# Transformer stack: delta-rule recurrence, dilated attention, gated MLP, sliding-window attention

A Trainium2 kernel in Tile, and a series of changes to it. Each change is traced through the code, then its result is given.

Weights arrive as pieces in a fixed order, are split into high and low float32r parts, and `mm` multiplies them with split activations in three products per K block into the two `pd` banks, from which an evacuation function reads. Between matmuls `tick` advances generator lanes: `rw_front`, `rw_inv` and `rw_back` compute the recurrence per head pair and sequence half, and `lane_a` runs attention in blocks. Working tiles of 1024 and 512 columns come from the pools `S4` and `S2`, each under a single tag. `f4` limits how many `S4` tiles the recurrence takes, with `inv_need` set aside for the triangular inverse. Tile orders the engines by data dependencies and grants slots in first-write order.

## The inputs

The reference program's inputs, by name, type and shape:

~~~text
x: float32 [1, 1024, 1024]
pre_norm_gain: float32 [1, 1024]
w_in: float32 [1, 1024, 9344]
rel_bias: float32 [32, 24]
rwkv_shift_mix: float32 [1, 1664]
rwkv_w0: float32 [1, 512]
rwkv_w_up: float32 [1, 64, 512]
rwkv_a0: float32 [1, 512]
rwkv_a_up: float32 [1, 64, 512]
rwkv_k_k: float32 [1, 512]
rwkv_k_a: float32 [1, 512]
rwkv_r_k: float32 [1, 8, 64]
rwkv_ln_w: float32 [1, 512]
rwkv_ln_b: float32 [1, 512]
w_up_attn: float32 [1, 512, 1024]
w_up_rwkv: float32 [1, 512, 1024]
w_out: float32 [1, 1024, 1024]
post_norm_gain: float32 [1, 1024]
a_w_in_2: float32 [1, 1024, 6144]
a_ln_g_2: float32 [1, 2048]
a_ln_b_2: float32 [1, 2048]
a_w_s_2: float32 [1, 8, 128, 128]
a_b_s_2: float32 [1, 8, 128]
a_w_out_2: float32 [1, 2048, 1024]
a_pre_g_2: float32 [1, 1024]
a_post_g_2: float32 [1, 1024]
kv_norm_g_2: float32 [1024]
w_k_2: float32 [1024, 256]
w_v_2: float32 [1024, 256]
b_w_in_2: float32 [1, 1024, 2048]
b_sinks_2: float32 [1, 16]
b_w_out_2: float32 [1, 1024, 1024]
b_pre_g_2: float32 [1, 1024]
b_post_g_2: float32 [1, 1024]
~~~

## The kernel

This version passes the check below. Parts that the changes do not touch are left out, as marked.

~~~python
import math
from contextlib import ExitStack
import numpy as np
import concourse.bass as bass
import concourse.tile as tile
from concourse import mybir
F32 = mybir.dt.float32
F32R = mybir.dt.float32r
I32 = mybir.dt.int32
AF = mybir.ActivationFunctionType
ALU = mybir.AluOpType
AX = mybir.AxisListType
PSUM = bass.MemoryType.PSUM
DRAM = bass.MemoryType.DRAM
T = 1024
D = 1024
NEG = -1.0e30
DECAY = 0.5 * math.exp(-0.5)
DILATIONS = (1, 4, 16)
STEPS = 128
NG_LATE = 4
C_ID, C_TRI, C_MASK, C_ONES, C_I2, C_HS, C_CAU, C_IB = 0, 128, 256, 384, 512, 576, 640, 768
C_END = 1024
def t5_bucket(dist):
    d = np.maximum(np.asarray(dist), 0)
    ratio = np.log(np.maximum(d, 1).astype(np.float32) / 16) / np.float32(math.log(2048 / 16))
    large = 16 + (ratio * 16).astype(np.int32)
    large = np.minimum(large, 31)
    return np.where(d < 16, d, large).astype(np.int32)
def shape_constants():
    p = np.arange(128)[:, None]
    c = np.arange(128)[None, :]
    k1 = np.zeros((128, C_END), np.float32)
    k1[:, C_ID:C_ID + 128] = p == c
    k1[:, C_TRI:C_TRI + 128] = (p // 64 == c // 64) & (p <= c)
    k1[:, C_MASK:C_MASK + 64] = (p % 64) < np.arange(64)[None, :]
    k1[:, C_MASK + 64:C_MASK + 128] = (p % 64) <= np.arange(64)[None, :]
    k1[:, C_ONES:C_ONES + 128] = p // 64 == c // 64
    k1[:, C_I2:C_I2 + 64] = (p % 64) == np.arange(64)[None, :]
    k1[:, C_HS:C_HS + 2] = p // 64 == np.arange(2)[None, :]
    k1[:, C_CAU:C_CAU + 128] = p <= c
    cols = np.arange(256)[None, :]
    k1[:, C_IB:C_END] = cols % 32 == 4 * (cols // 32) + p % 32 // 8
    one_hot = np.zeros((33, 3, 256), np.float32)
    rel = 191 - np.arange(256)
    valid = (rel >= 0) & (rel <= STEPS)
    for g, dil in enumerate(DILATIONS):
        b = t5_bucket(np.maximum(rel, 0) * dil)
        one_hot[b[valid], g, np.where(valid)[0]] = 1.0
        one_hot[32, g, ~valid] = 1.0
    dist = 128 + (np.arange(128)[:, None] % 64) - np.arange(192)[None, :]
    ok = (dist >= 0) & (dist < 128)
    swa = np.zeros((128, 2, 192), np.float32)
    swa[:, 0] = np.where(ok, dist, 0)
    swa[:, 1] = np.where(ok, 0.0, NEG)
    slopes = np.array([2.0 ** (-8.0 * (h + 1) / 16) for h in range(16)], np.float32)
    sl = np.zeros((128, 8), np.float32)
    for pr in range(8):
        sl[:64, pr] = -slopes[2 * pr]
        sl[64:, pr] = -slopes[2 * pr + 1]
    return {"const_a": k1, "const_hot": one_hot, "const_swa": swa, "const_slope": sl}
class Lane:
    def __init__(self, wait=2):
        self.gens = []
        self.wait = wait
        self.left = 0
    def add(self, g):
        self.gens.append(g)
    def tick(self):
        if self.left > 0:
            self.left -= 1
            return
        w = self.step()
        self.left = (w or self.wait) - 1
    def step(self):
        while self.gens:
            try:
                return next(self.gens[0]) or self.wait
            except StopIteration:
                self.gens.pop(0)
        return 0
class Core:
    def __init__(self, tc, I, out):
        self.tc, self.nc, self.I, self.out = tc, tc.nc, I, out
        self.lanes = []
        self.jit = None
        self.ticks = 0
    def s2(self, name, dtype=F32, parts=128):
        t = self.S2.tile([parts, 512], dtype, tag="s2", name=name)
        return t
    def s4(self, name, dtype=F32, parts=128):
        t = self.S4.tile([parts, 1024], dtype, tag="s4", name=name)
        return t
    def bank(self, name="pb"):
        t = self.pb.tile([128, 512], F32, tag="b", name=name)
        return t
    def tick(self):
        self.ticks += 1
        if self.ticks % 2 == 0:
            self.w_step()
        for ln in list(self.lanes):
            ln.tick()
        if self.jit is not None:
            self.jit()
    def drain(self, *lanes):
        while any(ln.gens for ln in lanes):
            for ln in lanes:
                ln.step()
    NRAW = 2
    def w_setup(self, pieces):
        self.pieces = pieces
        self.wr, self.wh = {}, {}
        self.w_dma, self.w_split, self.w_half = 0, 0, 0
        self.w_live = {}
        self.w_cap = {"f": 2, "t": 4, "u": 3}
# ... lines 116 to 151 left out
    def w_can_load(self):
        return self.w_dma < len(self.pieces) and self.w_dma - self.NRAW < self.w_split
    def w_can_split(self):
        if self.w_split >= self.w_dma:
            return False
        kind = self.pieces[self.w_split][1]
        return self.w_half > 0 or self.w_live.get(kind, 0) < self.w_cap[kind]
    def w_step(self):
        while self.w_can_load():
            self.w_load()
        if self.w_can_split():
            self.w_split_half()
# ... lines 164 to 171 left out
        def at(k):
            s = slice((k % m) * b, (k % m) * b + b)
            return his[k // m][:, s], los[k // m][:, s]
        return at
    def w_free(self, i):
        del self.wh[i]
        self.w_live[self.pieces[i][1]] -= 1
    def mm(self, ps, KT, op, after=None):
        nc = self.nc
        n, last = 0, 3 * KT - 1
        for k in range(KT):
            lh, ll, rh, rl = op(k)
            for a, b in ((lh, rh), (lh, rl), (ll, rh)):
                nc.tensor.matmul(ps, lhsT=a, rhs=b, start=(n == 0), stop=(n == last))
                n += 1
                if n % 4 == 0 and n <= last:
                    self.tick()
            if after is not None:
                after(k)
    def group(self, i, act, KT, half, evac, off=0):
        w = self.w_get(i)
        ps = self.pd.tile([128, 512], F32, tag="pd", name="pd")
        def op(k):
            wh, wl = w(k)
            ah, al = act(k, half)
            return wh[:, off:off + 128], wl[:, off:off + 128], ah, al
        self.mm(ps, KT, op)
        evac(ps, half)
        self.tick()
    def group_t(self, i0, act, KT, tt, evac, after=None, free=False):
        ps = self.pd.tile([128, 512], F32, tag="pd", name="pd")
        def op(k):
            wh, wl = self.w_get(i0 + k // 2)(k % 2)
            ah, al = act(k, tt)
            return ah, al, wh, wl
        def aft(k):
            if free and k % 2:
                self.w_free(i0 + k // 2)
            if after is not None:
                after(k)
        self.mm(ps, KT, op, aft)
        evac(ps, tt)
        self.tick()
    def rsqrt(self, pool, x, n=3):
        nc = self.nc
        shp = list(x.shape)
        y = pool.tile(shp, F32, tag="nt_0", name="nt_0")
        nc.vector.tensor_scalar(out=y.bitcast(I32), in0=x.bitcast(I32), scalar1=-0.5, scalar2=1597463007.0,
                                op0=ALU.mult, op1=ALU.add)
        for _ in range(n):
            a = pool.tile(shp, F32, tag="nt_a", name="nt_a")
            nc.vector.tensor_tensor(out=a, in0=y, in1=y, op=ALU.mult)
            b = pool.tile(shp, F32, tag="nt_b", name="nt_b")
            nc.vector.scalar_tensor_tensor(out=b, in0=a, scalar=-0.5, in1=x, op0=ALU.mult, op1=ALU.mult)
            y2 = pool.tile(shp, F32, tag="nt_y", name="nt_y")
            nc.vector.scalar_tensor_tensor(out=y2, in0=b, scalar=1.5, in1=y, op0=ALU.add, op1=ALU.mult)
            y = y2
        return y
    def rms(self, ss):
        ms = self.sm.tile(list(ss.shape), F32, tag="ms", name="ms")
        self.nc.vector.tensor_scalar(out=ms, in0=ss, scalar1=1.0 / D, scalar2=1e-6, op0=ALU.mult, op1=ALU.add)
        return self.rsqrt(self.sm, ms)
    def a8(self, name, dtype=F32R):
        t = self.A.tile([128, 4, 512], dtype, tag="a8", name=name)
        return t
    @staticmethod
    def act_views(hi, lo):
        def f(k, half):
            return hi[half, k // 4][:, k % 4, :], lo[half, k // 4][:, k % 4, :]
        def t(k, tt):
            s = slice((tt % 4) * 128, (tt % 4) * 128 + 128)
            return hi[tt // 4, k // 4][:, k % 4, s], lo[tt // 4, k // 4][:, k % 4, s]
        return f, t
# ... lines 245 to 254 left out
            pv = ps.rearrange("p (k t) -> p k t", k=4)
            hi, lo = Ahi[half, q][:, :, c0:c0 + 128], Alo[half, q][:, :, c0:c0 + 128]
            nc.scalar.activation(out=hi, in_=pv, func=AF.Copy)
            nc.vector.tensor_tensor(out=lo, in0=pv, in1=hi.bitcast(F32), op=ALU.subtract)
            yield 2
class Rwkv(Core):
    S4_LIM = 12
    def load_params(self):
        nc, I = self.nc, self.I
        def col(name, n):
            t = self.const.tile([128, n], F32, name="p_" + name)
            src = I[name]
            if name == "rwkv_r_k":
                src = src.rearrange("o h d -> o (h d)")
            nc.sync.dma_start(t, src.rearrange("o (c p) -> p (o c)", p=128))
            return t
        def fix(name, src, a, b):
            t = self.const.tile([128, src.shape[1]], F32, name=name)
            nc.gpsimd.tensor_scalar(out=t, in0=src, scalar1=a, scalar2=b, op0=ALU.mult, op1=ALU.add)
            return t
        self.mix = col("rwkv_shift_mix", 13)
        self.k_k = col("rwkv_k_k", 4)
        self.r_k = col("rwkv_r_k", 4)
        self.ln_w = col("rwkv_ln_w", 4)
        self.ln_b = col("rwkv_ln_b", 4)
        k_a = col("rwkv_k_a", 4)
        a0 = col("rwkv_a0", 4)
        self.omix = fix("omix", self.mix, -1.0, 1.0)
        self.c1 = fix("c1", k_a, 0.5, 0.0)
        self.c2 = fix("c2", k_a, -0.5, 1.0)
        self.ha0 = fix("ha0", a0, 0.5, 0.0)
    def rw_setup(self):
# ... lines 287 to 290 left out
        self.w0 = self.s2("w0")
        nc.sync.dma_start(self.w0, I["rwkv_w0"].to_broadcast([128, 512]))
        self.TT = []
        self.KS = []
        for i in range(2):
            t = self.s2("TT")
            self.TT.append(t.rearrange("p (n t) -> p n t", t=64))
            nc.gpsimd.memset(t, 0.0)
            ks = self.const.tile([128, 4, 2, 2], F32, name=f"KS{i}")
            self.KS.append(ks)
            nc.gpsimd.memset(ks, 1.0)
        g = self.s4("GAM")
        self.GAM = g[:, 0:520].rearrange("p (c t) -> p c t", t=65)
        nc.gpsimd.memset(g[:, 0:520], 1.0)
        self.low = self.s4("low")
        self.OR = self.dram.tile([4, 128, T], F32, name="OR")
        self.rw_pairs = {}
        self.rw_done = set()
        self.n4 = 0
        self.inv_need = 0
        self.lane_f, self.lane_i, self.lane_b = Lane(2), Lane(1), Lane(2)
    def rw_lanes(self):
        return [self.lane_b, self.lane_i, self.lane_f]
    def rw_pump(self, cond):
        while not cond():
            for ln in self.rw_lanes():
                ln.step()
    def rw_add(self, p):
        self.lane_f.add(self.rw_front(p, 0))
        self.lane_f.add(self.rw_front(p, 1))
    def f4(self, name):
        while self.n4 + self.inv_need >= self.S4_LIM:
            yield 1
        self.n4 += 1
        t = self.s4(name)
        return t
    def shift_evac(self, dst, mcol, after=None):
        nc = self.nc
        carry = self.sm.tile([128, 1], F32, tag="carry", name="carry")
        def evac(ps, half):
            s = slice(512 * half, 512 * half + 512)
            m, om = self.mix[:, mcol:mcol + 1], self.omix[:, mcol:mcol + 1]
            A = self.s2("shA")
            nc.scalar.activation(out=A, in_=ps, func=AF.Copy, scale=m)
            nc.vector.scalar_tensor_tensor(out=dst[:, 512 * half + 1:512 * half + 512], in0=ps[:, 1:512], scalar=om,
                                           in1=A[:, 0:511], op0=ALU.mult, op1=ALU.add)
            x = 512 * half
            if half == 0:
                nc.vector.tensor_scalar(out=dst[:, x:x + 1], in0=ps[:, 0:1], scalar1=om, scalar2=None, op0=ALU.mult)
                nc.vector.tensor_copy(out=carry, in_=A[:, 511:512])
            else:
                nc.vector.scalar_tensor_tensor(out=dst[:, x:x + 1], in0=ps[:, 0:1], scalar=om, in1=carry,
                                               op0=ALU.mult, op1=ALU.add)
            if after is not None:
                after(s)
        return evac
    def rw_front(self, p, hf):
        nc = self.nc
        u = 2 * p + hf
        par = u % 2
        r, k, v = [t[:, 512 * hf:512 * hf + 512] for t in self.rw_pairs[p]]
        pcol = slice(p, p + 1)
        pp = self.bank
        GAM, KS, TT = self.GAM, self.KS[par], self.TT[par]
        K = self.K
        ps1 = pp()
        for j in range(4):
            t0 = 512 * hf + 128 * j
            nc.tensor.matmul(ps1[:, 128 * j:128 * j + 128], lhsT=self.low[0:64, t0:t0 + 128],
                             rhs=self.up[0:64, 128 * p:128 * p + 128], start=True, stop=True)
        th = self.s2("th")
        nc.vector.tensor_tensor(out=th.rearrange("p (a b) -> p a b", b=128), in0=ps1.rearrange("p (a b) -> p a b", b=128),
                                in1=self.w0[:, 128 * p:128 * p + 128].unsqueeze(1).to_broadcast([128, 4, 128]), op=ALU.add)
        nc.scalar.activation(out=th, in_=th, func=AF.Tanh, scale=0.5)
        nc.vector.tensor_scalar(out=th, in0=th, scalar1=1.0, scalar2=None, op0=ALU.add)
        yield
        ps2 = pp()
        nc.tensor.matmul(ps2, lhsT=self.up[64:128, 128 * p:128 * p + 128],
                         rhs=self.low[64:128, 512 * hf:512 * hf + 512], start=True, stop=True)
        ta = self.s2("ta")
        nc.scalar.activation(out=ta, in_=ps2, func=AF.Tanh, scale=0.5, bias=self.ha0[:, pcol])
        sq = self.s2("sq")
        nc.scalar.activation(out=sq, in_=k, func=AF.Square, scale=self.k_k[:, pcol])
        kp = self.s2("kp")
        nc.vector.tensor_scalar(out=kp, in0=ta, scalar1=self.c1[:, pcol], scalar2=self.c2[:, pcol],
                                op0=ALU.mult, op1=ALU.add)
        nc.vector.tensor_tensor(out=kp, in0=kp, in1=k, op=ALU.mult)
        yield
        ARt = yield from self.f4("AR")
        AR = ARt.rearrange("p (c a e t) -> p c a e t", a=2, e=2, t=64)
        BKt = yield from self.f4("BK")
        BK = BKt.rearrange("p (c x) -> p c x", x=256)
        ps3 = pp()
        for j in range(4):
            nc.tensor.matmul(ps3[:, 128 * j:128 * j + 128], lhsT=th[:, 128 * j:128 * j + 128],
                             rhs=K[:, C_TRI:C_TRI + 128], start=True, stop=True)
        gam = GAM[:, :, 1:65]
        v3 = lambda t: t.rearrange("p (c t) -> p c t", t=64)
        ce = lambda t: t.rearrange("p (c e t) -> p c e t", e=2, t=64)
        kq = self.s2("kq")
        nc.gpsimd.tensor_scalar(out=kq, in0=k, scalar1=self.k_k[:, pcol], scalar2=None, op0=ALU.mult)
        nc.scalar.activation(out=gam, in_=v3(ps3), func=AF.Exp, scale=-DECAY)
        gC = self.sm.tile([128, 8], F32, tag="gC", name="gC", bufs=4)
        nc.gpsimd.tensor_copy(out=gC, in_=GAM[:, :, 64])
        ig = self.s2("ig")
        nc.scalar.activation(out=ig, in_=ps3, func=AF.Exp, scale=DECAY)
# ... lines 397 to 400 left out
        nc.vector.scalar_tensor_tensor(out=BK[:, :, 64:192], in0=x128(ta), scalar=1.0, in1=x128(t1),
                                       op0=ALU.add, op1=ALU.mult)
        yield 1
        nc.vector.tensor_tensor(out=BK.rearrange("p c (s t) -> p c s t", t=64)[:, :, 0:4:3, :],
                                in0=ce(kp), in1=ce(ig), op=ALU.mult)
        nc.vector.tensor_tensor(out=AR[:, :, 1], in0=ce(r), in1=gam.rearrange("p (c e) t -> p c e t", e=2), op=ALU.mult)
        rk = self.s2("rk")
        nc.vector.scalar_tensor_tensor(out=rk, in0=r, scalar=self.r_k[:, pcol], in1=kp, op0=ALU.mult, op1=ALU.mult)
        ps4 = pp()
        for c in range(8):
            o = 0 if c % 2 else 64
            nc.tensor.matmul(ps4[o:o + 64, 2 * c:2 * c + 2], lhsT=sq[:, 64 * c:64 * c + 64],
                             rhs=K[:, C_HS:C_HS + 2], start=True, stop=True)
        n2 = ps4[:, 0:16].rearrange("p (c e h) -> p c e h", e=2, h=2)
        for e in range(2):
            o = 0 if e else 64
            km = self.sm.tile([128, 4, 2], F32, tag="km", name="km")
            nc.vector.tensor_scalar(out=km[o:o + 64], in0=n2[o:o + 64, :, e, :], scalar1=1e-24, scalar2=None, op0=ALU.max)
            kr = self.sm.tile([128, 4, 2], F32, tag="kr", name="kr")
# ... lines 420 to 422 left out
        ps5 = pp()
        nc.tensor.matmul(ps5, lhsT=K[:, C_ONES:C_ONES + 128], rhs=rk, start=True, stop=True)
        bv = self.s2("bv")
        nc.vector.tensor_tensor(out=bv, in0=ps5, in1=v, op=ALU.mult)
# ... lines 427 to 429 left out
        UV = UVt.rearrange("p (c e h d) -> p c e h d", c=4, e=2, h=2)
# ... lines 431 to 435 left out
        nc.scalar.activation(out=UV[64:128, :, 1], in_=p7[64:128], func=AF.Copy)
        if hf == 1:
            self.rw_done.add(("v", p))
        yield
# ... lines 440 to 444 left out
        BS = BSt.rearrange("p (c e h d) -> p c e h d", c=4, e=2, h=2)
        for q in range(2):
# ... lines 447 to 452 left out
            nc.vector.tensor_tensor(out=BS[:, 2 * q:2 * q + 2], in0=ps8.rearrange("p (c e h d) -> p c e h d", c=2, e=2, h=2),
                                    in1=KS[:, 2 * q:2 * q + 2].unsqueeze(4).to_broadcast([128, 2, 2, 2, 64]), op=ALU.mult)
            yield
        GAt = yield from self.f4("GmA")
        GRt = yield from self.f4("GmR")
        GA_ = GAt.rearrange("p (e c h t) -> p e c h t", e=2, c=4, h=2)
        GR_ = GRt.rearrange("p (e c h t) -> p e c h t", e=2, c=4, h=2)
        for h in range(2):
            hs = slice(64 * h, 64 * h + 64)
            mk = []
            for a in range(2):
                m_ = self.s2("mk")
                nc.gpsimd.tensor_tensor(out=m_.rearrange("p (c t) -> p c t", t=64),
                                        in0=KS.rearrange("p c e h -> p (c e) h")[:, :, h:h + 1].to_broadcast([128, 8, 64]),
                                        in1=K[:, C_MASK + 64 * a:C_MASK + 64 * a + 64].unsqueeze(1).to_broadcast([128, 8, 64]),
                                        op=ALU.mult)
                mk.append(m_.rearrange("p (c e t) -> p c e t", e=2, t=64))
            for q in range(2):
                ps9 = pp()
# ... lines 472 to 475 left out
                p9 = ps9.rearrange("p (c e a t) -> p c e a t", c=2, e=2, a=2)
                for a, dst in enumerate((GA_, GR_)):
                    nc.vector.tensor_tensor(out=dst.rearrange("p e c h t -> p c e h t")[:, 2 * q:2 * q + 2, :, h, :],
                                            in0=p9[:, :, :, a, :], in1=mk[a][:, 2 * q:2 * q + 2], op=ALU.mult)
                yield
        self.n4 -= 1
        self.inv_need = 1
        d = dict(GA=GA_, GR=GR_, W1=W1, UV=UV, BS=BS, AR=AR, bv=bv, gC=gC)
        self.lane_i.add(self.rw_inv(p, hf, d))
        Gv = GA_.rearrange("p e c h t -> p c e h t")
        ps10 = pp()
        p10 = ps10.rearrange("p (c h d) -> p c h d", c=4, h=2)
        for c in range(4):
# ... lines 489 to 491 left out
                    nc.tensor.matmul(p10[o:o + 64, c, h, :], lhsT=Gv[o:o + 64, c, e, h, 0:64], rhs=UV[o:o + 64, c, e, h, :],
                                     start=True, stop=True)
        nc.scalar.activation(out=W1[:, :, :, 0:64], in_=p10, func=AF.Copy)
        yield
    def rw_inv(self, p, hf, d):
        nc = self.nc
        TT = self.TT[hf]
        GA_ = d["GA"]
        Gt = self.s2("Gd")
        Gd = Gt[:, 0:256].rearrange("p (n t) -> p n t", t=32)
        TN = Gt[:, 256:512].rearrange("p (n t) -> p n t", t=32)
        for e in range(2):
            for b in range(2):
                o = (0 if e else 64) + 32 * b
                src = GA_[o:o + 32, e].rearrange("p c h t -> p (c h) t")[:, :, 32 * b:32 * b + 32]
                if e:
                    nc.gpsimd.tensor_copy(out=Gd[o:o + 32], in_=src)
                else:
                    nc.scalar.copy(out=Gd[o:o + 32], in_=src)
        Xt = self.s2("X")
        X = Xt[:, 0:256].rearrange("p (a b) -> p a b", b=32)
        nc.gpsimd.tensor_copy(out=Xt[:, 0:256], in_=self.K[:, C_IB:C_END])
        yield 2
        Ut = self.s4("UC")
        U = Ut.rearrange("p (a b) -> p a b", b=32)
        nc.vector.transpose(out=U, in_=Gd.rearrange("p n t -> p t n").unsqueeze(2).to_broadcast([128, 32, 4, 8]))
        yield 1
        for j in range(31, 0, -1):
            b0 = j // 4
            w = 8 - b0
            x0 = 256 + 80 * (j % 2)
            tv = Xt[:, x0:x0 + w * j].rearrange("p (a b) -> p a b", b=j)
            nc.vector.tensor_tensor(out=tv, in0=U[:, j:j + 1, 0:j].to_broadcast([128, w, j]),
                                    in1=X[:, b0:8, j:j + 1].to_broadcast([128, w, j]), op=ALU.mult)
            nc.vector.tensor_tensor(out=X[:, b0:8, 0:j], in0=X[:, b0:8, 0:j], in1=tv, op=ALU.add)
            if j % 2 == 0:
                yield 1
        self.inv_need = 0
        for o in (0, 32, 64, 96):
            x = o ^ 64
            nc.vector.transpose(out=TT[x:x + 32, :, o % 64:o % 64 + 32].rearrange("p n (b q) -> p b q n", q=4), in_=X[o:o + 32])
        for o in (0, 64):
            nc.vector.transpose(out=TN[o:o + 32], in_=TT[o ^ 64:(o ^ 64) + 32, :, 0:32])
        d["TN"] = TN.rearrange("p (c h) t -> p c h t", h=2)
        yield 3
        self.lane_b.add(self.rw_back(p, hf, d))
    def rw_back(self, p, hf, d):
        nc = self.nc
        par = hf
        pp = self.bank
        K = self.K
        GA_, GR_, TN, W1, UV, BS, AR, bv, gC = [d[n] for n in ("GA", "GR", "TN", "W1", "UV", "BS", "AR", "bv", "gC")]
        Gv = GA_.rearrange("p e c h t -> p c e h t")
        Rv = GR_.rearrange("p e c h t -> p c e h t")
        TTv = self.TT[par].rearrange("p (c h) t -> p c h t", h=2)
        ps = pp()
        pz = ps[:, 0:256].rearrange("p (c h t) -> p c h t", c=4, h=2)
        for c in range(4):
            for h in range(2):
                for e in range(2):
                    i, o = (0, 96) if e else (64, 32)
                    nc.tensor.matmul(pz[o:o + 32, c, h, :], lhsT=Gv[i:i + 32, c, e, h, 32:64], rhs=TN[i:i + 32, c, h, :],
                                     start=True, stop=True)
        Zt = self.s2("Z")
        Z = Zt[:, 0:256].rearrange("p (c h t) -> p c h t", c=4, h=2)
# ... lines 557 to 561 left out
        for c in range(4):
            for h in range(2):
                for e in range(2):
                    i, o = (96, 64) if e else (32, 0)
                    nc.tensor.matmul(pz[o:o + 32, c, h, :], lhsT=Z[i:i + 32, c, h, :], rhs=TTv[i:i + 32, c, h, 32:64],
                                     start=True, stop=True)
# ... lines 568 to 590 left out
        NT = NTt.rearrange("p (c e t) -> p e c t", e=2, t=64)
# ... lines 592 to 611 left out
        S = self.S
# ... lines 613 to 634 left out
        mu = self.sm.tile([128, 2, 4], F32, tag="gmu", name="gmu")
        for h in range(2):
# ... lines 637 to 646 left out
            sm = self.sm.tile([128, 4], F32, tag="gsum", name="gsum")
# ... lines 648 to 656 left out
        vs = self.sm.tile([128, 4, 2], F32, tag="gvs", name="gvs")
        nc.vector.tensor_reduce(out=vs, in_=ysq, axis=AX.X, op=ALU.add)
        var = self.sm.tile([128, 4, 2], F32, tag="gvar", name="gvar")
# ... lines 660 to 671 left out
class Attn(Rwkv):
    def att_setup(self):
        self.pipe, self.depth = [], 1
        self.att_O = {}
        self.SD = self.dram.tile([4, 3, 2, 2, T], F32, name="SD")
        self.WD = self.dram.tile([4, 3, 2, T], F32, name="WD")
        self.OA = self.dram.tile([4, 128, T], F32, name="OA")
        self.lane_a, self.lane_m = Lane(2), Lane(4)
    def att_bias(self):
# ... lines 681 to 683 left out
        F = self.s4("Fb")
# ... lines 685 to 688 left out
        FD = self.FD = self.dram.tile([3, 8, 64, 256], F32, name="FD")
# ... lines 690 to 711 left out
    def perm(t, dil):
        return t.rearrange("p (r l) -> p l r", r=dil)
    def att_evac(self, dst, dil, scale):
        nc = self.nc
        def evac(ps, half):
            n = 512 // dil
            if dil == 1:
                o, i = dst[:, 512 * half:512 * half + 512], ps
            else:
                o = self.perm(dst, dil)[:, n * half:n * half + n, :]
                i = ps.rearrange("p (l r) -> p l r", r=dil)
            if half == 0 or scale is not None:
                nc.scalar.activation(out=o, in_=i, func=AF.Copy, scale=1.0 if scale is None else scale)
            else:
                nc.vector.tensor_copy(out=o, in_=i)
        return evac
    def att_v(self, u):
        nc = self.nc
        Vt = self.s4("V")
        V = Vt.rearrange("p (i c) -> p i c", i=8)
# ... lines 732 to 743 left out
    def att_A(self, u, b):
        nc = self.nc
        q, k, BT = u["q"], u["k"], u["bias"]
        L = u["L"]
# ... lines 748 to 760 left out
        ST = u["ST"]
# ... lines 762 to 772 left out
        if "nsink" in u:
            es = self.sm.tile([128, 2], F32, tag="es", name="es", bufs=3)
            nc.scalar.activation(out=es, in_=ST[:, 0, 2 * b:2 * b + 2], func=AF.Exp, bias=u["sink"])
            nc.vector.tensor_tensor(out=es, in0=es, in1=ST[:, 1, 2 * b:2 * b + 2], op=ALU.add)
            rd = self.sm.tile([128, 2], F32, tag="rd", name="rd", bufs=3)
# ... lines 778 to 781 left out
    def att_B(self, it):
# ... lines 783 to 785 left out
        PT = self.s2("PT")
# ... lines 787 to 844 left out
    def att_begin(self):
        while self.lane_i.gens or self.lane_b.gens:
            yield 1
        self.att_bias_load()
        yield 6
    def att_unit(self, u):
        if "bias" not in u:
            u["bias"] = self.BT[u["g"]][:, u["p"], :]
        t = self.sm.tile([128, 32], F32, tag="ST", name="ST", bufs=3)
        u["STt"] = t
        u["ST"] = t.rearrange("p (m s) -> p m s", m=2)
        for b in range(8):
            if len(self.pipe) > self.depth:
                self.att_C(self.pipe.pop(0))
            if len(self.pipe) >= self.depth:
                self.att_B(self.pipe[-self.depth])
                yield
            self.pipe.append(self.att_A(u, b))
            yield
    def att_flush(self):
        while self.pipe:
            rest = [it for it in self.pipe if "PT" not in it]
            if rest:
                self.att_B(rest[0])
                yield
            self.att_C(self.pipe.pop(0))
            yield
    def att_merge(self, p):
# ... lines 873 to 877 left out
        SD = self.SD[p]
# ... lines 879 to 905 left out
        nc.vector.reciprocal(out=rd, in_=ws[:, 0])
        nc.vector.tensor_tensor(out=w, in0=w, in1=rd.unsqueeze(1).to_broadcast([16, 3, 128]), op=ALU.mult)
        nc.sync.dma_start(self.WD[p].rearrange("g h (b x) -> (h b) g x", b=8), w)
        yield 4
        O = self.att_O.pop(p)
        for g in range(3):
            Wb = self.s4("Wb")
            for h in range(2):
                nc.sync.dma_start(Wb[64 * h:64 * h + 64, :], self.WD[p, g, h:h + 1, :].to_broadcast([64, T]))
            yield 4
            dil = DILATIONS[g]
            if g == 0:
                nc.gpsimd.tensor_tensor(out=O[0], in0=O[0], in1=Wb, op=ALU.mult)
            else:
                wv = Wb.rearrange("p (l r) -> p l r", r=dil)
                nc.gpsimd.tensor_tensor(out=wv, in0=self.perm(O[g], dil), in1=wv, op=ALU.mult)
                nc.gpsimd.tensor_tensor(out=O[0], in0=O[0], in1=Wb, op=ALU.add)
            yield 3
        nc.sync.dma_start(self.OA[p], O[0])
        self.att_done.add(p)
        yield
class Kernel(Attn):
    def setup(self, es):
        tc, nc, I = self.tc, self.nc, self.I
        P = lambda n, b, **k: es.enter_context(tc.tile_pool(name=n, bufs=b, **k))
        self.dram = P("dram", 1, space=DRAM)
        self.const = P("const", 1)
        self.sm = P("sm", 2)
        self.smg = P("smg", 2)
        self.A = P("A", 8)
        self.S4 = P("S4", 19)
        self.S2 = P("S2", 30)
        self.pd = P("pd", 2, space=PSUM)
        self.pb = P("pb", 6, space=PSUM)
        self.K = self.const.tile([128, C_END], F32, name="K")
        self.ident = self.K[:, C_ID:C_ID + 128]
        dt = lambda name, shape: self.dram.tile(shape, F32, name=name)
        self.SZR, self.SZA = dt("SZR", [4, 128, T]), dt("SZA", [4, 128, T])
# ... lines 944 to 949 left out
    def plan(self):
        I = self.I
# ... lines 952 to 954 left out
        self.first = {}
        def fm(name, view, cols, gain=None):
            self.first[name] = len(pc)
            for c in cols:
                pc.append((view[:, :, c:c + 128], "f", gain))
        def tm(name, view, KT, kind):
            self.first[name] = len(pc)
            n = view.shape[2]
            for c in range(0, n, 512):
                for k in range(0, KT, 2):
                    pc.append((view[:, k:k + 2, c:c + 512], kind, None))
        self.order_g = list(range(57, 57 + NG_LATE))
        zg = list(range(53, 57)) + list(range(36, 40)) + list(range(57 + NG_LATE, 73))
        order = [52]
# ... lines 969 to 993 left out
    def halves(self, name, big):
        if big:
            t = self.s4(name)
            return [t[:, 0:512], t[:, 512:1024]]
        return [self.s2(name), self.s2(name)]
    def bc_row(self, name):
        t = self.s4("row")
        self.nc.sync.dma_start(t, self.I[name].to_broadcast([128, 1024]))
        return t
    def phase0(self):
        nc, I = self.nc, self.I
        xt = {}
        def load(tt):
            t = self.s4("xt")
            nc.sync.dma_start(t, I["x"][0, 128 * tt:128 * tt + 128, :])
            xt[tt] = t
# ... lines 1010 to 1019 left out
        def steps(t0):
            xh = []
            ss = self.sm.tile([128, 2], F32, tag="ss", name="ss")
# ... lines 1023 to 1045 left out
        for t0 in (4, 6):
            self.lane_n.add(steps(t0))
    def ev_g(self, dst):
        nc = self.nc
        def evac(ps, half):
            t = self.s2("gt")
            nc.scalar.activation(out=t, in_=ps, func=AF.Tanh, scale=0.5)
            nc.sync.dma_start(dst[:, 512 * half:512 * half + 512], t)
        return evac
    def phase1(self):
# ... lines 1056 to 1060 left out
        def ev_low():
            def after(s):
                nc.scalar.activation(out=self.low[0:64, s], in_=self.low[0:64, s], func=AF.Tanh)
            return self.shift_evac(self.low, 12, after)
        def ev_z(dst):
            def evac(ps, half):
                t = self.s2("zt")
                nc.scalar.activation(out=t, in_=ps, func=AF.Tanh, scale=0.5)
                nc.vector.scalar_tensor_tensor(out=t, in0=t, scalar=1.0, in1=ps, op0=ALU.add, op1=ALU.mult)
                nc.sync.dma_start(dst[:, 512 * half:512 * half + 512], t)
            return evac
# ... lines 1072 to 1103 left out
    def phase1a(self):
        self.att_setup()
        self.rw_pump(lambda: not self.lane_f.gens)
        self.lane_a.add(self.att_begin())
        self.lanes = self.rw_lanes() + [self.lane_a, self.lane_m]
        act = self.act_f
        i0 = self.first["pa"]
        u = None
        for n, (p, g, c) in enumerate(self.order_a):
            dil = DILATIONS[g]
            if c == 2:
                while len(self.lane_a.gens) > 4:
                    for ln in self.lanes:
                        ln.step()
                u = dict(p=p, g=g, L=T // dil, end=self.att_end1)
            nm = ("q", "k", "vT")[c]
            u[nm] = self.s4(nm)
            ev = self.att_evac(u[nm], dil, 0.125 if c == 0 else None)
            for half in range(2):
                self.group(i0 + n, act, 8, half, ev)
            self.w_free(i0 + n)
            if c == 2:
                self.lane_a.add(self.att_v(u))
            if c == 0:
                self.lane_a.add(self.att_unit(u))
        self.lane_a.add(self.att_flush())
        i0 = self.first["pg"]
        for half in range(2):
            if half:
                self.gate_setup()
            for j, f in enumerate(self.order_g):
                self.group(i0 + len(self.order_g) * half + j, act, 8, half, self.ev_g(self.GT[f - 57]))
                self.w_free(i0 + len(self.order_g) * half + j)
    def gated(self, o, sz, half, dst):
        nc = self.nc
        s = slice(512 * half, 512 * half + 512)
        ld = []
        for pr in range(5):
            if pr < 4:
                a, b = self.s2("oa"), self.s2("ob")
                nc.sync.dma_start(a, o[pr][:, s])
                nc.sync.dma_start(b, sz[pr][:, s])
                ld.append((a, b))
            if pr:
                yield 2
                a, b = ld.pop(0)
                nc.vector.scalar_tensor_tensor(out=a, in0=a, scalar=0.5, in1=b, op0=ALU.mult, op1=ALU.mult)
                self.split(a, *dst(pr - 1))
        yield 1
    def gate_setup(self):
        self.or_h, self.or_l = {}, {}
        self.lane_g = Lane(2)
        self.lanes = self.lanes + [self.lane_g]
        self.lane_g.add(self.gated_or(0))
    def gated_or(self, half):
        h, l = self.a8("or_hi"), self.a8("or_lo")
        self.or_h[half, 0], self.or_l[half, 0] = h, l
        yield from self.gated(self.OR, self.SZR, half, lambda pr: (h[:, pr, :], l[:, pr, :]))
    def split(self, src, hi, lo, scale=None):
        nc = self.nc
        nc.scalar.activation(out=hi, in_=src, func=AF.Copy)
        nc.vector.tensor_tensor(out=lo, in0=src, in1=hi.bitcast(F32), op=ALU.subtract)
    def phase2(self):
        nc = self.nc
        m1 = {}
        gts = {}
        def gate(n):
            if n < 32:
                t = self.s2("gate")
                half, f = n // 8 % 2, n % 8
                nc.sync.dma_start(t, self.GT[f + 8 * (n < 16)][:, 512 * half:512 * half + 512])
                gts[n] = t
        def ev_r(n):
            f = n % 8
            def evac(ps, half):
                if f % 4 == 0:
                    m1[half, f // 4] = self.a8("m1", F32)
                nc.vector.scalar_tensor_tensor(out=m1[half, f // 4][:, f % 4, :], in0=gts.pop(n), scalar=1.0, in1=ps,
                                               op0=ALU.add, op1=ALU.mult)
            return evac
        def ev_a(n):
            f = n % 8
            def evac(ps, half):
                g = gts.pop(n)
                nc.vector.scalar_tensor_tensor(out=g, in0=g, scalar=1.0, in1=ps, op0=ALU.add, op1=ALU.mult)
                m = self.s2("mg")
                nc.gpsimd.tensor_tensor(out=m, in0=g, in1=m1[half, f // 4][:, f % 4, :], op=ALU.add)
                nc.gpsimd.tensor_scalar(out=m, in0=m, scalar1=0.5, scalar2=None, op0=ALU.mult)
                nc.sync.dma_start(self.MG[f][:, 512 * half:512 * half + 512], m)
            return evac
# ... lines 1194 to 1233 left out
    def out_proj(self, name, KT, src, post, xsrc, xdst, nxt, big):
# ... lines 1235 to 1242 left out
        raw, hl = {}, {}
        st = dict(load=0, split=0, used=0, wait=0)
        cap = 2 if big else 5
        def jit_load():
# ... lines 1247 to 1262 left out
        def jit():
            st["wait"] -= 1
            if st["wait"] <= 0 and st["split"] < len(chunks) and st["split"] - st["used"] < cap:
                jit_split()
                st["wait"] = 2
        ss0 = self.const.tile([128, 8], F32, name="ss0_" + name)
        done = set()
# ... lines 1270 to 1276 left out
        def after(k):
            if k % jk == jk - 1:
                st["used"] += 1
        def ev0(ps, tt):
            o = self.s2("o0")
            nc.scalar.activation(out=o, in_=ps, func=AF.Copy)
            nc.sync.dma_start(self.O0[tt], o)
            j = self.s2("junk")
            nc.scalar.activation(out=j, in_=ps, func=AF.Square, accum_out=ss0[:, tt:tt + 1])
# ... lines 1286 to 1293 left out
        def ev1(ps, tt):
            j = self.s2("junk")
            ss = self.sm.tile([128, 1], F32, tag="ss1", name="ss1")
# ... lines 1297 to 1307 left out
        def norm(tt, x):
            yield 2
            xh = self.halves("xh", big)
            sv = self.sm.tile([128, 2], F32, tag="sv", name="sv")
            for h in range(2):
                nc.scalar.activation(out=xh[h], in_=x[h], func=AF.Square, accum_out=sv[:, h:h + 1])
            s1 = self.sm.tile([128, 1], F32, tag="s1", name="s1")
# ... lines 1315 to 1337 left out
    def gmlp_prep(self):
        nc, I = self.nc, self.I
        self.WC = self.s4("WC")
        WC = self.WC.rearrange("p (g t) -> p g t", g=8)
# ... lines 1342 to 1364 left out
        self.hg = self.const.tile([128, 16], F32, name="hg")
# ... lines 1366 to 1368 left out
    def phase3(self):
# ... lines 1370 to 1373 left out
        V = {}
        bst = self.const.tile([128, 8, 4, 6], F32, name="bst")
        def vt(tt, q):
            if (tt, q // 2) not in V:
                V[tt, q // 2] = self.s4("V")
            return V[tt, q // 2][:, 512 * (q % 2):512 * (q % 2) + 512]
        def ln(tt):
            mv = self.sm.tile([128, 2], F32, tag="mv", name="mv")
            nc.vector.bn_aggr(out=mv, in_=bst[:, tt].rearrange("p a b -> p (a b)"))
            var = self.sm.tile([128, 1], F32, tag="lv", name="lv")
# ... lines 1384 to 1395 left out
            def ev(ps, tt, q=q):
                v = vt(tt, q)
                nc.scalar.activation(out=v, in_=ps, func=AF.Gelu_apprx_tanh)
                nc.vector.bn_stats(out=bst[:, tt, q, :], in_=v)
                if q == 3:
                    lane_l.add(ln(tt))
# ... lines 1402 to 1409 left out
        WC = self.WC.rearrange("p (g t) -> p g t", g=8)
        i0 = self.first["a_zu"]
        def spatial(ct, out):
# ... lines 1413 to 1416 left out
            Q = self.s2("Q")
# ... lines 1418 to 1434 left out
            def ev_z(ps, half):
                t = self.s2("tz")
                nc.scalar.activation(out=t, in_=ps, func=AF.Tanh, scale=0.5)
                nc.vector.scalar_tensor_tensor(out=t, in0=t, scalar=1.0, in1=ps, op0=ALU.add, op1=ALU.mult)
                tz[half] = t
# ... lines 1440 to 1462 left out
    def _late(self, lane, ev):
        def f(ps, half):
            self.drain(lane)
            ev(ps, half)
        return f
    def swa_prep(self):
# ... lines 1469 to 1471 left out
        sl = self.const.tile([128, 8], F32, name="slope")
        nc.sync.dma_start(sl, I["const_slope"])
        self.sink = self.const.tile([128, 8], F32, name="sink")
        self.nsink = self.const.tile([128, 8], F32, name="nsink")
# ... lines 1476 to 1489 left out
    def phase4(self):
# ... lines 1491 to 1500 left out
        def ev_k(j):
            def evac(ps, half):
                s = slice(512 * half, 512 * half + 512)
                for a in range(2):
                    src = ps[64 * a:64 * a + 64, :]
                    for b in range(2):
                        if b:
                            nc.vector.tensor_copy(out=K2[2 * j + a][64 * b:64 * b + 64, s], in_=src)
                        else:
                            nc.scalar.copy(out=K2[2 * j + a][64 * b:64 * b + 64, s], in_=src)
            return evac
# ... lines 1512 to 1524 left out
        def end(u, Og):
            self.Oh[u["p"]] = Og
        for p in range(8):
# ... lines 1528 to 1534 left out
            V = us[kv // 2]["V"][0][0]
# ... lines 1536 to 1552 left out
    def run(self):
        with self.tc.manual_schedule(), ExitStack() as es:
            self.setup(es)
            nc, I = self.nc, self.I
            self.kvg = self.const.tile([128, 8], F32, name="kvg")
            self.bpg = self.const.tile([128, 8], F32, name="bpg")
# ... lines 1559 to 1570 left out
INS = ["x", "pre_norm_gain", "w_in", "rel_bias", "rwkv_shift_mix", "rwkv_w0", "rwkv_w_up", "rwkv_a0", "rwkv_a_up",
# ... lines 1572 to 1574 left out
def kernel_body(tc, I, out):
    Kernel(tc, I, out).run()
def kernel(**inputs):
# ... lines 1578 to 1583 left out
    for name, a in values.items():
        arrays[f"in_{name}_dram"] = a
        I[name] = nc.dram_tensor(f"in_{name}_dram", a.shape, mybir.dt.from_np(a.dtype), kind="ExternalInput").ap()
    out = nc.dram_tensor("out_0_dram", (1, T, D), F32, kind="ExternalOutput").ap()
# ... lines 1588 to 1592 left out
~~~

## The check

Each version is built for the chip and then run in the instruction-level simulator with its race detector on. The run must end, and the outputs must be finite and agree with the reference within bounds. A version can fail by a data race (a PSUM bank conflict among them), a semaphore race, a deadlock, NaN or inf, wrong values, a read of memory that it has not written, or a refusal by the build. The simulator fills memory that was never written with NaN and refuses most reads of bytes that still belong to an earlier tile. Tile gives a tile its slot at its first write; tiles of one tag take their slots in the order in which the code first writes them, while other ready work may be reordered; a deadlock over slots is found when the kernel is built.

## Change 1, to the kernel above

~~~diff
--- before.py
+++ after.py
@@ -39,8 +39,6 @@
     k1[:, C_I2:C_I2 + 64] = (p % 64) == np.arange(64)[None, :]
     k1[:, C_HS:C_HS + 2] = p // 64 == np.arange(2)[None, :]
     k1[:, C_CAU:C_CAU + 128] = p <= c
-    cols = np.arange(256)[None, :]
-    k1[:, C_IB:C_END] = cols % 32 == 4 * (cols // 32) + p % 32 // 8
     one_hot = np.zeros((33, 3, 256), np.float32)
     rel = 191 - np.arange(256)
     valid = (rel >= 0) & (rel <= STEPS)
@@ -302,6 +300,9 @@
         g = self.s4("GAM")
         self.GAM = g[:, 0:520].rearrange("p (c t) -> p c t", t=65)
         nc.gpsimd.memset(g[:, 0:520], 1.0)
+        self.Ls = [self.dram.tile([2, 2, 8, 32, 32], F32, name=f"Ls{i}") for i in range(2)]
+        self.Ts = [self.dram.tile([2, 2, 8, 32, 32], F32, name=f"Ts{i}") for i in range(2)]
+        self.Tn = [self.dram.tile([2, 8, 32, 32], F32, name=f"Tn{i}") for i in range(2)]
         self.low = self.s4("low")
         self.OR = self.dram.tile([4, 128, T], F32, name="OR")
         self.rw_pairs = {}
@@ -479,7 +480,12 @@
                                             in0=p9[:, :, :, a, :], in1=mk[a][:, 2 * q:2 * q + 2], op=ALU.mult)
                 yield
         self.n4 -= 1
-        self.inv_need = 1
+        for e in range(2):
+            o = 0 if e else 64
+            for b in range(2):
+                nc.sync.dma_start(self.Ls[par][b, e].rearrange("n j t -> j n t"),
+                                  GA_[o + 32 * b:o + 32 * b + 32, e].rearrange("p c h t -> p (c h) t")[:, :, 32 * b:32 * b + 32])
+        self.inv_need = 2
         d = dict(GA=GA_, GR=GR_, W1=W1, UV=UV, BS=BS, AR=AR, bv=bv, gC=gC)
         self.lane_i.add(self.rw_inv(p, hf, d))
         Gv = GA_.rearrange("p e c h t -> p c e h t")
~~~

The change stops filling the `C_IB` columns of `const_a`, adds DRAM tiles `Ls`, `Ts` and `Tn`, writes blocks of `GA_` to `Ls`, and sets `inv_need` to 2. Two things are to be checked: whether `X` in `rw_inv` still starts from the values its column updates need, and whether `f4` with `inv_need` at 2 still lets every `rw_front` obtain its `S4` tiles.

`k1` begins as `np.zeros((128, C_END), np.float32)`, and the deleted lines put ones where `cols % 32 == 4 * (cols // 32) + p % 32 // 8`, an identity spread over the partitions. Columns 768 to 1023 now stay zero. `rw_inv` still runs `nc.gpsimd.tensor_copy(out=Xt[:, 0:256], in_=self.K[:, C_IB:C_END])`, so `X` starts at zero. Each of the 31 updates adds `U[:, j:j + 1, 0:j]` times `X[:, b0:8, j:j + 1]`, a product with zero, so `X` ends at zero. The transposes carry zeros into the diagonal blocks of `TT` and into `TN`, and the `pz` matmuls with `rhs=TN[i:i + 32, c, h, :]` give zero too. An inverse that must have a unit diagonal is empty.

`f4` waits while `self.n4 + self.inv_need >= self.S4_LIM`, so 2 admits one tile fewer than 1. `rw_inv` takes `UC` through `self.s4`, outside that gate, and reaches `self.inv_need = 0` without waiting for a front, after which `f4` opens again. The added DMAs only read `GA_`. The kernel ends with finite, wrong outputs.

Verdict: it gives wrong values.

Result: the version gave wrong values.

~~~text
output 0 (1, 1024, 1024): relative error 5.678e-01 (under 2e-2 is asked for); farthest at (0, 924, 60): 2.748624324798584 for -3.5673866271972656
~~~

## Change 2, to the kernel above

This one passes the check and is taken as given; a later change starts from it.

~~~diff
--- before.py
+++ after.py
@@ -39,8 +39,6 @@
     k1[:, C_I2:C_I2 + 64] = (p % 64) == np.arange(64)[None, :]
     k1[:, C_HS:C_HS + 2] = p // 64 == np.arange(2)[None, :]
     k1[:, C_CAU:C_CAU + 128] = p <= c
-    cols = np.arange(256)[None, :]
-    k1[:, C_IB:C_END] = cols % 32 == 4 * (cols // 32) + p % 32 // 8
     one_hot = np.zeros((33, 3, 256), np.float32)
     rel = 191 - np.arange(256)
     valid = (rel >= 0) & (rel <= STEPS)
@@ -212,7 +210,7 @@
         self.mm(ps, KT, op, aft)
         evac(ps, tt)
         self.tick()
-    def rsqrt(self, pool, x, n=3):
+    def rsqrt(self, pool, x, n=4):
         nc = self.nc
         shp = list(x.shape)
         y = pool.tile(shp, F32, tag="nt_0", name="nt_0")
@@ -302,6 +300,9 @@
         g = self.s4("GAM")
         self.GAM = g[:, 0:520].rearrange("p (c t) -> p c t", t=65)
         nc.gpsimd.memset(g[:, 0:520], 1.0)
+        self.Ls = [self.dram.tile([2, 2, 8, 32, 32], F32, name=f"Ls{i}") for i in range(2)]
+        self.Ts = [self.dram.tile([2, 2, 8, 32, 32], F32, name=f"Ts{i}") for i in range(2)]
+        self.Tn = [self.dram.tile([2, 8, 32, 32], F32, name=f"Tn{i}") for i in range(2)]
         self.low = self.s4("low")
         self.OR = self.dram.tile([4, 128, T], F32, name="OR")
         self.rw_pairs = {}
@@ -479,7 +480,12 @@
                                             in0=p9[:, :, :, a, :], in1=mk[a][:, 2 * q:2 * q + 2], op=ALU.mult)
                 yield
         self.n4 -= 1
-        self.inv_need = 1
+        for e in range(2):
+            o = 0 if e else 64
+            for b in range(2):
+                nc.sync.dma_start(self.Ls[par][b, e].rearrange("n j t -> j n t"),
+                                  GA_[o + 32 * b:o + 32 * b + 32, e].rearrange("p c h t -> p (c h) t")[:, :, 32 * b:32 * b + 32])
+        self.inv_need = 2
         d = dict(GA=GA_, GR=GR_, W1=W1, UV=UV, BS=BS, AR=AR, bv=bv, gC=gC)
         self.lane_i.add(self.rw_inv(p, hf, d))
         Gv = GA_.rearrange("p e c h t -> p c e h t")
@@ -495,45 +501,40 @@
         yield
     def rw_inv(self, p, hf, d):
         nc = self.nc
-        TT = self.TT[hf]
-        GA_ = d["GA"]
-        Gt = self.s2("Gd")
-        Gd = Gt[:, 0:256].rearrange("p (n t) -> p n t", t=32)
-        TN = Gt[:, 256:512].rearrange("p (n t) -> p n t", t=32)
-        for e in range(2):
-            for b in range(2):
-                o = (0 if e else 64) + 32 * b
-                src = GA_[o:o + 32, e].rearrange("p c h t -> p (c h) t")[:, :, 32 * b:32 * b + 32]
-                if e:
-                    nc.gpsimd.tensor_copy(out=Gd[o:o + 32], in_=src)
-                else:
-                    nc.scalar.copy(out=Gd[o:o + 32], in_=src)
-        Xt = self.s2("X")
-        X = Xt[:, 0:256].rearrange("p (a b) -> p a b", b=32)
-        nc.gpsimd.tensor_copy(out=Xt[:, 0:256], in_=self.K[:, C_IB:C_END])
-        yield 2
-        Ut = self.s4("UC")
-        U = Ut.rearrange("p (a b) -> p a b", b=32)
-        nc.vector.transpose(out=U, in_=Gd.rearrange("p n t -> p t n").unsqueeze(2).to_broadcast([128, 32, 4, 8]))
-        yield 1
-        for j in range(31, 0, -1):
-            b0 = j // 4
-            w = 8 - b0
-            x0 = 256 + 80 * (j % 2)
-            tv = Xt[:, x0:x0 + w * j].rearrange("p (a b) -> p a b", b=j)
-            nc.vector.tensor_tensor(out=tv, in0=U[:, j:j + 1, 0:j].to_broadcast([128, w, j]),
-                                    in1=X[:, b0:8, j:j + 1].to_broadcast([128, w, j]), op=ALU.mult)
-            nc.vector.tensor_tensor(out=X[:, b0:8, 0:j], in0=X[:, b0:8, 0:j], in1=tv, op=ALU.add)
+        par = hf
+        TT = self.TT[par]
+        yield 4
+        Xt = self.s4("X")
+        X = Xt[0:32].rearrange("p (a b) -> p a b", b=32)
+        nc.sync.dma_start(X, self.Ls[par].rearrange("b e n j t -> (b e n) j t"))
+        yield 5
+        tm = self.s2("Xt")
+        for j in range(1, 31):
+            w = 31 - j
+            tv = tm[0:32, 256 * (j % 2):256 * (j % 2) + j * w].rearrange("p (a b) -> p a b", b=w)
+            nc.vector.tensor_tensor(out=tv, in0=X[:, 0:j, j:j + 1].to_broadcast([32, j, w]),
+                                    in1=X[:, j:j + 1, j + 1:32].to_broadcast([32, j, w]), op=ALU.mult)
+            nc.vector.tensor_tensor(out=X[:, 0:j, j + 1:32], in0=X[:, 0:j, j + 1:32], in1=tv, op=ALU.add)
             if j % 2 == 0:
                 yield 1
+        nc.vector.memset(Xt[0:32, 0:1024:33], 1.0)
+        XNt = self.s4("XN")
+        XN = XNt[0:16].rearrange("p (a b) -> p a b", b=32)
+        nc.gpsimd.tensor_copy(out=XN, in_=X[0:16].rearrange("p c t -> p t c"))
+        nc.sync.dma_start(self.Ts[par].rearrange("b e n j t -> (b e n) j t"), X)
+        nc.sync.dma_start(self.Tn[par].rearrange("e n j t -> (e n) j t"), XN)
         self.inv_need = 0
-        for o in (0, 32, 64, 96):
-            x = o ^ 64
-            nc.vector.transpose(out=TT[x:x + 32, :, o % 64:o % 64 + 32].rearrange("p n (b q) -> p b q n", q=4), in_=X[o:o + 32])
-        for o in (0, 64):
-            nc.vector.transpose(out=TN[o:o + 32], in_=TT[o ^ 64:(o ^ 64) + 32, :, 0:32])
+        TNt = self.s2("TN")
+        TN = TNt[:, 0:256].rearrange("p (n t) -> p n t", t=32)
+        yield 5
+        for e in range(2):
+            o = 0 if e else 64
+            nc.sync.dma_start(TN[o:o + 32], self.Tn[par][e].rearrange("n j t -> j n t"))
+            for b in range(2):
+                o = 64 * e + 32 * b
+                nc.sync.dma_start(TT[o:o + 32, :, 32 * b:32 * b + 32], self.Ts[par][b, e].rearrange("n j t -> j n t"))
         d["TN"] = TN.rearrange("p (c h) t -> p c h t", h=2)
-        yield 3
+        yield 8
         self.lane_b.add(self.rw_back(p, hf, d))
     def rw_back(self, p, hf, d):
         nc = self.nc
~~~

## Change 3, to the kernel above

~~~diff
--- before.py
+++ after.py
@@ -79,6 +79,26 @@
             except StopIteration:
                 self.gens.pop(0)
         return 0
+class Bag:
+    def __init__(self):
+        self.gens = []
+    def add(self, g):
+        self.gens.append([0, g])
+    def tick(self):
+        for e in list(self.gens):
+            if e[0] > 0:
+                e[0] -= 1
+            else:
+                self.advance(e)
+    def advance(self, e):
+        try:
+            e[0] = (next(e[1]) or 2) - 1
+        except StopIteration:
+            self.gens.remove(e)
+    def step(self):
+        if self.gens:
+            self.advance(self.gens[0])
+        return 0
 class Core:
     def __init__(self, tc, I, out):
         self.tc, self.nc, self.I, self.out = tc, tc.nc, I, out
@@ -375,6 +395,8 @@
         nc.vector.tensor_scalar(out=kp, in0=ta, scalar1=self.c1[:, pcol], scalar2=self.c2[:, pcol],
                                 op0=ALU.mult, op1=ALU.add)
         nc.vector.tensor_tensor(out=kp, in0=kp, in1=k, op=ALU.mult)
+        rk = self.s2("rk")
+        nc.vector.scalar_tensor_tensor(out=rk, in0=r, scalar=self.r_k[:, pcol], in1=kp, op0=ALU.mult, op1=ALU.mult)
         yield
         ARt = yield from self.f4("AR")
         AR = ARt.rearrange("p (c a e t) -> p c a e t", a=2, e=2, t=64)
@@ -404,8 +426,6 @@
         nc.vector.tensor_tensor(out=BK.rearrange("p c (s t) -> p c s t", t=64)[:, :, 0:4:3, :],
                                 in0=ce(kp), in1=ce(ig), op=ALU.mult)
         nc.vector.tensor_tensor(out=AR[:, :, 1], in0=ce(r), in1=gam.rearrange("p (c e) t -> p c e t", e=2), op=ALU.mult)
-        rk = self.s2("rk")
-        nc.vector.scalar_tensor_tensor(out=rk, in0=r, scalar=self.r_k[:, pcol], in1=kp, op0=ALU.mult, op1=ALU.mult)
         ps4 = pp()
         for c in range(8):
             o = 0 if c % 2 else 64
~~~

The change adds a class `Bag` that no printed line uses, and computes `rk` in `rw_front` before the `AR` and `BK` tiles are requested. Two things are to be checked: whether `r` and `kp` hold their final values where `rk` is now computed, and whether the `S2` slots suffice in the new first-write order with `rk` held across the `f4` waits until the `ps5` matmul.

`kp` is formed as `c1 * ta + c2` and then multiplied by `k`; the new lines stand directly after that multiply. `r` is a slice of a tile in `self.rw_pairs[p]`, an input of the front. The `scalar_tensor_tensor` depends on `kp`, so Tile runs it behind the multiply, and the later `in0=ce(kp)` only reads. `rk` is the product r · `r_k` · kp that the `ps5` matmul sums.

`rk` is now first written after `kp` and before `kq`. Its inputs include no `AR` or `BK`, and it is now written before both, so its write does not hold later `S2` tiles behind their `S4` slots. While `f4` yields, the front holds `th`, `ta`, `sq`, `kp` and `rk`; `up`, `w0` and two `TT` tiles make nine. Two live "f" pieces of 1024 columns, as high and low parts of 512, add eight, and `Gd` and `X` two: 19 of 30, leaving eleven for evacuations and `rw_back`. `ps5` frees `rk` and needs only `K` and a `pb` bank. `rw_setup` still builds its lanes from `Lane`, so `Bag` takes no part.

Verdict: it passes the check.

Result: the version passed the check.

## Change 4, on top of change 2

This one passes the check and is taken as given; later changes start from it.

~~~diff
--- before.py
+++ after.py
@@ -19,8 +19,8 @@
 DILATIONS = (1, 4, 16)
 STEPS = 128
 NG_LATE = 4
-C_ID, C_TRI, C_MASK, C_ONES, C_I2, C_HS, C_CAU, C_IB = 0, 128, 256, 384, 512, 576, 640, 768
-C_END = 1024
+C_ID, C_TRI, C_MASK, C_ONES, C_I2, C_HS, C_CAU = 0, 128, 256, 384, 512, 576, 640
+C_END = 768
 def t5_bucket(dist):
     d = np.maximum(np.asarray(dist), 0)
     ratio = np.log(np.maximum(d, 1).astype(np.float32) / 16) / np.float32(math.log(2048 / 16))
~~~

## Change 5, on top of change 4

~~~diff
--- before.py
+++ after.py
@@ -210,7 +210,7 @@
         self.mm(ps, KT, op, aft)
         evac(ps, tt)
         self.tick()
-    def rsqrt(self, pool, x, n=4):
+    def rsqrt(self, pool, x, n=3):
         nc = self.nc
         shp = list(x.shape)
         y = pool.tile(shp, F32, tag="nt_0", name="nt_0")
~~~

The change lowers the default Newton step count of `rsqrt` from 4 to 3. Two things are to be checked: whether three steps from the integer seed `nt_0` reach the accuracy that the outputs of `rms` and the other callers need, and whether the returned `nt_y` tile stays valid until its last reader under the shorter rotation of two slots.

The seed is `-0.5` times the bits of `x` plus `1597463007.0`, the integer form of the reciprocal-square-root guess, with a relative error near 3.4e-2. The fp32 arithmetic on those bits rounds by tens of units in 2^23, about 1e-5 more. Each pass forms `a = y*y`, `b = -0.5*a*x` and `(b + 1.5)*y`, the Newton step, which turns an error e into about 1.5e². Three passes give about 1.8e-3, 5e-6 and 4e-11. The last lies below fp32 rounding of 6e-8, so a fourth pass would have nothing left to correct.

Each pass writes one `nt_y`, three per call in place of four, over two slots. The third takes the slot of the first, whose readers `a` and `y2` belong to the second pass and are already emitted. The returned tile shares the tag with one other slot, so a later call can use that slot for its first `nt_y` and waits for the returned tile's last reader before its second. That holds for three passes exactly as for four, since both need a second tile. No read meets a slot given away early.

Verdict: it passes the check.

Result: the version passed the check.

## Change 6, on top of change 4

~~~diff
--- before.py
+++ after.py
@@ -480,12 +480,7 @@
                                             in0=p9[:, :, :, a, :], in1=mk[a][:, 2 * q:2 * q + 2], op=ALU.mult)
                 yield
         self.n4 -= 1
-        for e in range(2):
-            o = 0 if e else 64
-            for b in range(2):
-                nc.sync.dma_start(self.Ls[par][b, e].rearrange("n j t -> j n t"),
-                                  GA_[o + 32 * b:o + 32 * b + 32, e].rearrange("p c h t -> p (c h) t")[:, :, 32 * b:32 * b + 32])
-        self.inv_need = 2
+        self.inv_need = 1
         d = dict(GA=GA_, GR=GR_, W1=W1, UV=UV, BS=BS, AR=AR, bv=bv, gC=gC)
         self.lane_i.add(self.rw_inv(p, hf, d))
         Gv = GA_.rearrange("p e c h t -> p c e h t")
~~~

The change removes the DMAs in `rw_front` that copy blocks of `GA_` into `Ls`, and sets `inv_need` to 1 in place of 2. Two things are to be checked: whether every byte of `Ls` that `rw_inv` loads into `X` has been written, and whether `inv_need` reserves enough of `S4` for the `X` and `XN` tiles that `rw_inv` takes.

`rw_inv` still loads `X` from `self.Ls[par]`, and the deleted loop held the writes of `Ls`. `X` would take bytes never written, NaN in the simulator. That fault needs a run; slots are settled earlier, at the build.

`rw_inv` takes `X` and `XN` from `S4`, while `inv_need` reserves one. After `rw_front(p, 1)`, `AR`, `GA`, `GR`, `W1`, `UV` and `BS` wait for `rw_back`. `f4` admits up to n4 = 11, so during the 24 ticks before `XN` the next front adds `AR`, `BK`, `W1`, `UV` and `BS`. With `X`, `GAM`, `low`, the next pair's r, k, v and `NRAW = 2` raw pieces, all 19 slots are held.

`XN` is the twentieth. The six go free in `rw_back`, queued after `TN`, which is loaded from `Tn`, written from `XN`. The five belong to a front whose `GmA` stands behind `XN`. r, k, v stay for that pair's second half. The raw pieces wait for a split, which at the cap of two live "f" pieces waits for a later `w_free`; its parts, and evacuation tiles such as `shA`, then stand behind `TN` in `S2`. No slot can return, and the build deadlocks at `XN`.

Verdict: it deadlocks.

Result: the version deadlocked.

~~~text
DeadlockException: Deadlock detected!
Tile XN_3625 (needed by I-3626, InstTensorCopy from kernel.py::518) is waiting for a slot of tag 's4' of pool 'S4' (bufs=19); all of that tag's slots are held by AR_2602, AR_3389, BK_3390, BS_2694, BS_3501, GAM_284, GmA_2855, GmR_3081, UV_2660, UV_3462, W1_2659, W1_3461, X_3329, low_292, rkv_2830, rkv_2918, rkv_3053, wraw_3414, wraw_3589.
If the tiles on a line above must be live at the same time, raise bufs= for their tag or give some of them another tag.
  line 1584, in kernel: with tile.TileContext(nc) as tc:
~~~
